# A change to a kernel

A Trainium2 kernel in raw Bass. Each change is traced through the code before it is run; then its result is given, and at the end why.

## The inputs

From the reference program:

~~~python
D_MODEL = 1024
BATCH = 1
SEQ = 512
DEPTH = 1
GRID_W = 64
CTX_LEN = 256
EPS = 1e-6
N_MOD = 6
F32 = jnp.float32
GLA_HEADS = 4
GLA_DK = 128
GLA_DV = 256
GLA_QK = GLA_HEADS * GLA_DK
GLA_V = GLA_HEADS * GLA_DV
GLA_RANK = 16
GLA_TAU = 16.0
GLA_CHUNK = 64
FNET_GROUPS = 4
FNET_WIDTH = D_MODEL
FNET_GROUP_DIM = FNET_WIDTH // FNET_GROUPS
SSD_INNER = 2 * D_MODEL
SSD_HEADDIM = 64
SSD_HEADS = SSD_INNER // SSD_HEADDIM
SSD_GROUPS = 4
SSD_STATE = 128
SSD_CONV = 5
SSD_CONV_DIM = SSD_INNER + 2 * SSD_GROUPS * SSD_STATE
SSD_CHUNK = 64
N_EXPERTS = 16
N_EXPERT_GROUPS = 4
EXPERTS_PER_GROUP = N_EXPERTS // N_EXPERT_GROUPS
TOP_K = 2
D_FF_EXPERT = 512
PROJ_SIZES = (
    GLA_QK,
    GLA_QK,
    GLA_V,
    GLA_V,
    GLA_RANK,
    GLA_RANK,
    FNET_WIDTH,
    SSD_INNER,
    SSD_CONV_DIM,
    SSD_HEADS,
    SSD_HEADS,
    D_MODEL,
    D_MODEL,
    D_MODEL,
)
D_IN_PROJ = sum(PROJ_SIZES)
kernel_name = 'hybrid_gla_fnet_ssd_moe_diffusion_trunk'
~~~

The reference program's inputs, by name, type and shape:

~~~text
x: float32 [1, 512, 1024]
c: float32 [1, 1024]
ctx: float32 [1, 256, 1024]
c_ctx: float32 [1024]
ada_w: float32 [1, 1024, 6144]
ada_b: float32 [1, 6144]
norm1_g: float32 [1, 1024]
norm2_g: float32 [1, 1024]
w_in: float32 [1, 1024, 12384]
gla_a_w: float32 [1, 2, 16, 512]
gla_a_b: float32 [1, 2, 512]
gla_norm_g: float32 [1, 256]
gla_proj: float32 [1, 1024, 1024]
fnet_proj: float32 [1, 1024, 1024]
ssd_conv_w: float32 [1, 5, 3072]
ssd_conv_b: float32 [1, 3072]
ssd_dt_bias: float32 [1, 2, 32]
ssd_a_log: float32 [1, 2, 32]
ssd_d: float32 [1, 32]
ssd_norm_g: float32 [1, 2048]
ssd_proj: float32 [1, 2048, 1024]
w_out: float32 [1, 1024, 1024]
router_w: float32 [1024, 16]
router_b: float32 [16]
exp_w1: float32 [1, 16, 1024, 512]
exp_w3: float32 [1, 16, 1024, 512]
exp_w2: float32 [1, 16, 512, 1024]
final_g: float32 [1024]
~~~

## The kernel

This version passes the check below. Parts that the changes do not touch are left out, as marked.

~~~python
from contextlib import ExitStack
import numpy as np
import concourse.bass as bass
from concourse import mybir
F32 = mybir.dt.float32
BF16 = mybir.dt.bfloat16
I32 = mybir.dt.int32
ALU = mybir.AluOpType
ACT = mybir.ActivationFunctionType
AX = mybir.AxisListType
P = 128
D = 1024
T = 512
C = 256
NT = C + T
KD = D // P
TL = T // P
TC = C // P
TT = TL + TC
EPS = 1e-6
N_MOD = 6
GRID_W = 64
GH, GDK, GDV = 4, 128, 256
GQK, GV, GR = GH * GDK, GH * GDV, 16
TAU = 16.0
SI, SHD, SH, SG, SN, SK = 2048, 64, 32, 4, 128, 5
HPG = SH // SG
GW = HPG * SHD
SGN = SG * SN
SCD = SI + 2 * SGN
NE, NG, EPG, FF = 16, 4, 4, 512
SIZES = (GQK, GQK, GV, GV, GR, GR, D, SI, SCD, SH, SH, D, D, D)
OFF = [sum(SIZES[:i]) for i in range(len(SIZES) + 1)]
Q0, K0, V0, R0, LR0, _, U0, Z0, X0, DT0, _, GA0, GB0, GC0, D_IN = OFF
B0, C0 = X0 + SI, X0 + SI + SGN
FG = D // 4
H = T // 2
E1 = H + 1
C1 = P + 1
NG4 = D // FG
BIG = 1e30
ROWS_A_TILE = 32
NQ = P // ROWS_A_TILE
HF = FF // NQ
DQ = D // NQ
XTILES = 2 * T // ROWS_A_TILE + NE + 4
def spans(sizes):
    at, out = 0, {}
    for name, n in sizes:
        out[name] = (at, at + n)
        at += n
    return out, at
COLS, NCOL = spans([("c", 2 * KD), ("ada_b", N_MOD * KD), ("norm1", KD), ("norm2", KD), ("a_b", 2 * GH),
                    ("gla_norm", GDV // P), ("conv_w", SCD // P * SK), ("conv_b", SCD // P), ("ssd_norm", SI // P)])
ROWS, NROW = spans([("dt_bias", 2 * SH), ("a_log", 2 * SH), ("ssd_d", SH), ("router_b", NE),
                    ("first16", NE), ("first4", NG), ("filled_tiles", T // ROWS_A_TILE - 1)])
SQ, NSQ = spans([("ident", P), ("upto", P), ("from", P), ("ones", P)])
def build(nc, a, out):
    with ExitStack() as ctx:
        def sem(name):
            return ctx.enter_context(nc.semaphore(name))
        W = 53100
        arena = ctx.enter_context(nc.sbuf_tensor("arena", [P, W], F32))
        psum = ctx.enter_context(nc.psum_tensor("psum", [P, 8 * 512], F32))
        top = [0]
        def view(off, dims):
            n = int(np.prod(dims))
            v = arena[:, off:off + n]
            if len(dims) == 1:
                return v
            names = "abcde"[:len(dims)]
            return v.rearrange(f"p ({' '.join(names)}) -> p {' '.join(names)}", **dict(zip(names, dims)))
        def alloc(*dims):
            off = top[0]
            top[0] += int(np.prod(dims))
            top[0] += top[0] % 2
            assert top[0] <= W, top[0]
            return view(off, dims)
        NS = 3
        ring = [alloc(8 * 512) for _ in range(NS)]
        col = alloc(NCOL)
        row = alloc(NROW)
# ... lines 83 to 86 left out
        NSM = 2 * SH + 3 * GR
        LRP = (2 * SH, 2 * SH + 2 * GR)
# ... lines 89 to 96 left out
        def c_(name):
            return col[:, COLS[name][0]:COLS[name][1]]
        def r_(name):
            return row[:, ROWS[name][0]:ROWS[name][1]]
        def s_(name):
            return sq[:, SQ[name][0]:SQ[name][1]]
        ident = s_("ident")
# ... lines 104 to 119 left out
        RAW = C + T + 8
        LAT = C + 6
# ... lines 122 to 124 left out
        BT = alloc(NT)
        CT = alloc(T)
# ... lines 127 to 134 left out
        NM = 4
        mm = [alloc(TL, P) for _ in range(NM)]
        S = [alloc(GW) for _ in range(2)]
# ... lines 138 to 207 left out
        g1row = alloc(D)
        g2q = alloc(DQ)
        XT = alloc(DQ // P, NQ, ROWS_A_TILE)
        assert top[0] <= phase_base
# ... lines 212 to 219 left out
        ra = alloc(TL, NE)
        rb = alloc(TL, NE)
        oh = [alloc(TL, NE) for _ in range(2)]
        slot_of = alloc(TL, NE)
        before = alloc(TL + 1, NE)
        cnt = alloc(NE)
        over = alloc(NE, T // ROWS_A_TILE - 1)
        ntile = alloc(NE)
        first_tile = alloc(NE + 2)
        first_tile_i = alloc(NE + 2).bitcast(I32)
        share = alloc(2, TL)
        xidx = alloc(2 * TL).bitcast(I32)
        xrow = alloc(D)
        sg = alloc(HF)
        hg = alloc(HF)
        heT = alloc(NQ, ROWS_A_TILE)
        ysb = alloc(2 * DQ)
        junk2 = xrow
        route_T = xrow[:, 0:T]
        wset0 = top[0]
        wmem = [[alloc(8 * 512) for _ in range(3)], ring,
                [view(phase_base, (8 * 512,)), view(phase_base + 8 * 512, (8 * 512,)), alloc(8 * 512)]]
        NW = len(wmem)
        w13 = [view(off, (2, KD, FF)) for off in (wset0, 0, phase_base)]
        yback = view(wset0, (2 * TL, D))
        v_off = gate_top + GH * T + GH * NT
        oT = view(v_off, (KD, T))
        zeros = yT[:, 0:2, :].rearrange("p a b -> p (a b)")
        slots = nc.dram_tensor("slots", [XTILES * ROWS_A_TILE, D], F32).ap()
# ... lines 249 to 252 left out
        def S_(name):
            if name not in made:
                made[name] = sem(name)
            return made[name]
# ... lines 257 to 260 left out
        def bank(key):
            b, n, _ = place[key]
            return psum[:, b * 512:(b + n) * 512]
        def is_full(key):
            return full[place[key][0]], place[key][2] + 1
        def is_free(key):
            return free[place[key][0]], place[key][2] + 1
        def open_(pe, key, n=1, lo=0, hi=8):
            b = nxt.get((lo, hi), lo)
            if b + n > hi:
                b = lo
            nxt[(lo, hi)] = b + n if b + n < hi else lo
            for o in dict.fromkeys(owner[b:b + n]):
                if o is not None:
                    pe.wait_ge(*is_free(o))
            assert key not in place, key
            place[key] = (b, n, turn[b])
            turn[b] += 1
            owner[b:b + n] = [key] * n
            return bank(key)
        strips = []
        aside_at = {}
        def strip(pe, pieces):
            n = len(strips)
            strips.append([pieces, None])
            pe.wait_ge(strip_in[n % NS], 16 * sum(len(strips[i][0]) for i in range(n % NS, n + 1, NS)))
            return ring[n % NS]
        def strip_used(key):
            strips[-1][1] = key
        def strip_over(n):
            key = strips[n][1]
            return (S_(key[1]), key[2]) if key[0] == "sem" else is_full(key)
        def w_cols(w, c0, n=512, r0=0, rows=D):
            return w[r0:r0 + rows, c0:c0 + n].rearrange("(k p) n -> p k n", p=P)
        def full_strip(pe, w, c0, n=512, r0=0, rows=D):
            k = rows // P
            slot = strip(pe, [(lambda s: s[:, 0:k * n].rearrange("p (k n) -> p k n", k=k), w_cols(w, c0, n, r0, rows))])
            return slot[:, 0:k * n].rearrange("p (k n) -> p k n", k=k)
        w_in = a["w_in"][0]
        ada_w = a["ada_w"][0]
        ORDER = ([0, 1, 2, 3, 4, 5], [1, 0, 5, 4, 3, 2])
        Z_FRONT = 11
        Z_STATES = (3, 3, 3, 2, 1, 1)
        side = [("v", 1, t) for t in range(TT)] + [("ga", m) for m in range(KD)]
        SIDE_AHEAD = len(side) * KD // (2 * GH) - TT
        SIDE_TURN = 2
        block = ctx.enter_context(nc.Block())
        ENG = 3
        def phase_end(eng, n):
            eng.drain().then_inc(S_("phase_done"), 1)
            eng.wait_ge(S_("phase_done"), ENG * n)
        def x_turn(pe, g, m, lo=0):
            pe.wait_ge(S_("xc_ready"), g * 4 + m + 1)
            for half in range(2):
                key = ("xtok", g, m, half)
                ps = open_(pe, key, 1, lo, 8)
                for t in range(3):
                    tt = half * 3 + t
                    ins = nc.tensor.transpose(ps[:, t * P:(t + 1) * P], xcT[:, tt * P:(tt + 1) * P], ident)
                ins.then_inc(is_full(key)[0], 1)
        def gla_z(pe, h, d):
            key = ("gz", h * 2 + d)
            ps = open_(pe, key, 2, 0, 2)
            for c0, c1 in ((0, T), (T, NT)):
                ins = nc.tensor.matmul(ps[:, c0:c1], aw[LRP[d]:LRP[d] + GR, h * P:(h + 1) * P],
                                       lr2[LRP[d]:LRP[d] + GR, c0:c1],
                                       start=True, stop=True)
            ins.then_inc(is_full(key)[0], 1)
        @block.tensor
        def _(pe):
            mmul = nc.tensor.matmul
            def project_T(slot, m, src, key, nctx=False, lo=0, hi=8):
                ps = open_(pe, key, 2 if nctx else 1, lo, hi)
                for k in range(KD):
                    ins = mmul(ps[:, 0:T], slot[:, k, m * P:(m + 1) * P], src[:, k, C:NT],
                               start=(k == 0), stop=(k == KD - 1))
                if nctx:
                    for k in range(KD):
                        ins = mmul(ps[:, T:T + C], slot[:, k, m * P:(m + 1) * P], src[:, k, 0:C],
                                   start=(k == 0), stop=(k == KD - 1))
                ins.then_inc(is_full(key)[0], 1)
            def project_tok(slot, n, src, t, key):
                ps = open_(pe, key)
                for k in range(KD):
                    ins = mmul(ps[:, 0:n], src[:, k, t * P:(t + 1) * P], slot[:, k, 0:n],
                               start=(k == 0), stop=(k == KD - 1))
                ins.then_inc(is_full(key)[0], 1)
# ... lines 348 to 402 left out
            def next_part(g, i):
                if g < SG:
                    B_part(g, i)
                    return
                if i == 0:
                    gc[0] = full_strip(pe, w_in, GC0)
                    open_(pe, ("gc", 0), 1, 2, 4)
                for k in range(KD * i // 7, KD * (i + 1) // 7):
                    ins = mmul(bank(("gc", 0))[:, :], gc[0][:, k, 0:P], hT[:, k, C:NT],
                               start=(k == 0), stop=(k == KD - 1))
                if i == 6:
                    ins.then_inc(is_full(("gc", 0))[0], 1)
            def project_C(g):
                project_T(bc[0], 1, hT, ("C", g), lo=0, hi=2)
                strip_used(("C", g))
                if g:
                    y_turn(g - 1)
# ... lines 420 to 446 left out
            def y_turn(g, hi=8):
                pe.wait_ge(S_("yz_ready"), (g + 1) * TL)
                for m in range(4):
                    key = ("yT", g, m)
                    ps = open_(pe, key, 1, 0, hi)
                    for c in range(TL):
                        ins = nc.tensor.transpose(ps[:, c * P:(c + 1) * P], yacc[:, c, m * P:(m + 1) * P], ident)
                    ins.then_inc(is_full(key)[0], 1)
# ... lines 455 to 482 left out
                def z_part(n):
                    for q in range(z_done[0], z_done[0] + n):
                        t, k = q // KD, q % KD
                        key = ("z", g, t)
                        if k == 0:
                            open_(pe, key, 1, 3 if t == TL - 1 else 2, 4)
                        ins = mmul(bank(key)[:, :], hT[:, k, (TC + t) * P:(TC + t + 1) * P], slot[:, k, :],
                                   start=(k == 0), stop=(k == KD - 1))
                        if k == KD - 1:
                            ins.then_inc(is_full(key)[0], 1)
                    z_done[0] += n
# ... lines 494 to 496 left out
                def rows_of(d, h):
                    key = ("R", g, d, h)
                    ps = open_(pe, key, 1, 0, 2)
                    hh = g * HPG + h
                    pe.wait_ge(*is_free(("acsT", d)))
                    ins = mmul(ps[:, :], selb[0:3 * SH, hh:hh + 1].to_broadcast([3 * SH, P]),
                               rowsT[0:3 * SH, d, :], start=True, stop=True)
                    ins.then_inc(is_full(key)[0], 1)
# ... lines 505 to 550 left out
            def ada_turn(s):
                pe.wait_ge(S_("ada_summed"), s - 3)
                for i in range(4):
                    m = (s - 4) * 4 + i
                    ins = mmul(bank(("mod2",))[:, m:m + 1], ada_acc[s % 2][:, i * P:(i + 1) * P], ones[:, 0:1],
                               start=True, stop=True)
                ins.then_inc(S_("ada_turned"), 1)
                if s == 11:
                    ins = mmul(bank(("mod2",))[:, 32:33], ones, ones[:, 0:1], start=True, stop=True)
                    ins.then_inc(is_full(("mod2",))[0], 1)
# ... lines 561 to 687 left out
            def branch(w, src, name):
                for j in range(2):
                    slot = full_strip(pe, w, j * 512)
                    for m in range(4):
                        key = (name, j * 4 + m)
                        ps = open_(pe, key)
                        for k in range(KD):
                            ins = mmul(ps[:, :], slot[:, k, m * P:(m + 1) * P], src[:, k, :],
                                       start=(k == 0), stop=(k == KD - 1))
                        ins.then_inc(is_full(key)[0], 1)
                    strip_used((name, j * 4 + 3))
# ... lines 699 to 702 left out
            def gate_half(c0, name, j):
                slot = full_strip(pe, w_in, c0 + j * 512)
                for m in range(4):
                    project_T(slot, m, hT, (name, j * 4 + m))
                    strip_used((name, j * 4 + m))
            def aside(name, pieces, used):
                n = len(strips)
                strips.append([pieces, used])
                aside_at[name] = (ring[n % NS], strip_in[n % NS],
                                  16 * sum(len(strips[i][0]) for i in range(n % NS, n + 1, NS)))
# ... lines 713 to 788 left out
            for name, c0 in (("g1", 2 * KD), ("g2", 5 * KD)):
                for j in range(2):
                    key = (name, j)
                    ps = open_(pe, key)
                    for i in range(4):
                        m = c0 + j * 4 + i
                        ins = mmul(ps[:, i * P:(i + 1) * P], mod[:, m, 0:1].to_broadcast([P, P]), ident,
                                   start=True, stop=True)
                    ins.then_inc(is_full(key)[0], 1)
# ... lines 798 to 802 left out
            for k in range(KD):
# ... lines 804 to 806 left out
                for t in range(TL):
                    ins = nc.tensor.transpose(ps[:, t * P:(t + 1) * P], yo[:, t, k * P:(k + 1) * P], ident)
                ins.then_inc(is_full(key)[0], 1)
            key = ("routeT",)
# ... lines 811 to 819 left out
            for t in range(TL):
                ins = mmul(ps[:, t * NE:(t + 1) * NE], route_T[0:NE, t * P:(t + 1) * P], ident[0:NE, 0:NE],
                           start=True, stop=True)
            ins.then_inc(is_full(key)[0], 1)
            pe.wait_ge(S_("picked"), 1)
            ps = open_(pe, ("rank",))
            picks = slot_of.rearrange("p t e -> p (t e)")
            mmul(ps[:, 0:TL * NE], mask[0], picks, start=True, stop=True)
            ins = mmul(ps[:, TL * NE:2 * TL * NE], ones, picks, start=True, stop=True)
            ins.then_inc(is_full(("rank",))[0], 1)
            R = ROWS_A_TILE
            psU = open_(pe, ("U",), 1, 1, 2)
            psX = open_(pe, ("X",), 1, 2, 3)
            psD = open_(pe, ("D",), 1, 3, 4)
            psH = open_(pe, ("H",), 1, 4, 5)
            def turn_x():
                for i in range(DQ // P):
                    ins = nc.tensor.transpose(psX[:, i * P:(i + 1) * P], xrow[:, i * P:(i + 1) * P], ident)
                ins.then_inc(S_("x_turned"), 1)
            def up(p, j):
                pe.wait_ge(S_("x_ready"), j + 1)
                pe.sem_inc(S_("pe_passed"), 1)
                for k in range(KD):
                    for q in range(NQ):
                        ins = mmul(psU[q * R:(q + 1) * R, 0:2 * HF], XT[:, k % 2, k // 2, :],
                                   w13[p][:, :, k, q * HF:(q + 1) * HF], start=(k == 0), stop=(k == KD - 1))
                ins.then_inc(S_("u_full"), 1)
            def turns(j):
                pe.wait_ge(S_("xrow_in"), j * 16 + 32)
                pe.sem_inc(S_("pe_passed"), 1)
                turn_x()
                pe.wait_ge(S_("he_ready"), j + 1)
                pe.sem_inc(S_("pe_passed"), 1)
                nc.tensor.transpose(psH[:, 0:P], hg, ident).then_inc(S_("h_turned"), 1)
            def down(p, j):
                w2 = wmem[p][2].rearrange("p (k n) -> p k n", k=NQ)
                pe.wait_ge(S_("y_ready"), j + 1)
                pe.sem_inc(S_("pe_passed"), 1)
                pe.wait_ge(S_("heT_ready"), j + 1)
                pe.sem_inc(S_("pe_passed"), 1)
                for k in range(NQ):
                    for q in range(NQ):
                        ins = mmul(psD[q * R:(q + 1) * R, 0:DQ], heT[:, k, :],
                                   w2[:, k, q * DQ:(q + 1) * DQ], start=(k == 0), stop=(k == NQ - 1))
                ins.then_inc(S_("down_full"), 1)
            def expert(e, p, arrived):
                at = lambda i: first_tile_i[0:1, i:i + 1] if isinstance(e, int) else first_tile_i[0:1, bass.ds(i, 1)]
                lo = pe.value_load(at(e), min_val=0, max_val=XTILES)
                hi = pe.value_load(at(e + 1), min_val=1, max_val=XTILES)
                pe.wait_ge(S_("w_in%d" % p), arrived)
                pe.sem_inc(S_("pe_passed"), 1)
                with pe.Fori(lo, hi) as j:
                    up(p, j)
                    turns(j)
                    down(p, j)
            pe.wait_ge(S_("xrow_in"), 16)
            turn_x()
            pe.wait_ge(S_("tiles_known"), 1)
            with pe.Fori(0, NE // NW) as trio:
                for p in range(NW):
                    expert(trio * NW + p, p, trio * 48 + 48)
            expert(NE - 1, 0, NE // NW * 48 + 48)
        @block.sync
        def _(sp):
            sp.dma_start(col, a["cols"]).then_inc(S_("cols_in"), 16)
            for n, (pieces, _) in enumerate(strips):
                if n >= NS:
                    sp.wait_ge(*strip_over(n - NS))
                for dst, src in pieces:
                    sp.dma_start(dst(ring[n % NS]), src).then_inc(strip_in[n % NS], 16)
                if n == 0:
                    sp.dma_start(row, a["rows"]).then_inc(S_("rows_in"), 16)
            sp.wait_ge(S_("phase_done"), ENG * 4)
            def weights(e, p, names):
                for name in names:
                    src = a[name][0, e] if isinstance(e, int) else a[name][0, bass.ds(e, 1), :, :].rearrange("o r n -> (o r) n")
                    k = FF // P if name == "exp_w2" else KD
                    i = ("exp_w1", "exp_w3", "exp_w2").index(name)
                    sp.dma_start(wmem[p][i].rearrange("p (k n) -> p k n", k=k), src.rearrange("(k p) n -> p k n", p=P))\
                        .then_inc(S_("w_in%d" % p), 16)
            UP, DOWN = ("exp_w1", "exp_w3"), ("exp_w2",)
# ... lines 901 to 907 left out
            def renew(e, p):
                used = sp.value_load(first_tile_i[0:1, e - 2:e - 1] if isinstance(e, int) else first_tile_i[0:1, bass.ds(e - 2, 1)],
                                     min_val=1, max_val=XTILES)
                sp.wait_ge(S_("u_full"), used)
                weights(e, p, UP)
                sp.wait_ge(S_("down_full"), used)
                weights(e, p, DOWN)
            with sp.Fori(1, NE // NW) as trio:
                for p in range(NW):
                    renew(trio * NW + p, p)
# ... lines 918 to 924 left out
        def _(act):
            run = nc.scalar.activation
            n_ = [0]
            def step(ins):
                n_[0] += 1
                ins.then_inc(S_("act_step"), 1)
                act.wait_ge(S_("act_step"), n_[0])
# ... lines 932 to 953 left out
            for s in range(4):
                key = ("modrow", s)
                act.wait_ge(*is_full(key))
                run(modrow[0:2, s * 512:(s + 1) * 512], bank(key)[0:2, :], ACT.Copy).then_inc(is_free(key)[0], 1)
            act.wait_ge(S_("modA1"), 1)
            for k in range(KD):
# ... lines 960 to 971 left out
            run(lr2[2 * SH:NSM, C:NT], ps[2 * SH:NSM, 0:T], ACT.Copy)
            run(lr2[2 * SH:NSM, 0:C], ps[2 * SH:NSM, T:NT], ACT.Copy).then_inc(is_free(key)[0], 1)
            act.wait_ge(S_("dt_negabs"), 1)
            run(tmpd[1], tmpd[1], ACT.Exp).then_inc(S_("dt_exp"), 1)
            act.wait_ge(S_("dt_w"), 1)
            run(wend, dt, ACT.Ln).then_inc(S_("dt_ln"), 1)
            def raw_evac(key, rn):
                if rn >= 2:
                    act.wait_ge(S_("conv_done"), rn - 1)
                act.wait_ge(*is_full(key))
                ps = bank(key)
                dst = raw[rn % 2]
                if key[0] != "C":
                    step(run(dst[:, 2:2 + C], ps[:, T:T + C], ACT.Copy))
                run(dst[:, LAT:LAT + T], ps[:, 0:T], ACT.Copy).then_inc(is_free(key)[0], 1)
            act.wait_ge(S_("raw_zero"), 1)
            raw_evac(("B", 0), 0)
# ... lines 989 to 993 left out
            for d in range(2):
                act.wait_ge(*is_full(("acsT", d)))
                ps = bank(("acsT", d))
                ps = ps.bitcast(BF16)
                run(rowsT[0:3 * SH, d, :], ps[0:3 * SH, 0:T], ACT.Copy).then_inc(is_free(("acsT", d))[0], 1)
            def yT_evac(g):
                if g == 0:
                    act.wait_ge(S_("x_zeroed"), 16)
                for m in range(4):
                    key = ("yT", g, m)
                    act.wait_ge(*is_full(key))
                    blk = g * 4 + m
                    run(yT[:, blk, :], bank(key)[:, :], ACT.Identity, scale=c_("ssd_norm")[:, blk:blk + 1],
                        bias=0.0).then_inc(is_free(key)[0], 1)
            for g in range(SG):
# ... lines 1009 to 1028 left out
                def xtok_evac(m):
                    if g:
                        act.wait_ge(S_("xw_ready"), g * 10)
                        act.wait_ge(S_("xdt_ready"), g * 2)
                        act.wait_ge(S_("y_started"), g)
                    for half in range(2):
                        key = ("xtok", g, m, half)
                        act.wait_ge(*is_full(key))
                        ps = bank(key)
                        run(xtok[:, half * 3:half * 3 + 3, m * P:(m + 1) * P],
                                 ps[:, 0:3 * P].rearrange("p (t n) -> p t n", t=3), ACT.Copy).then_inc(is_free(key)[0], 1)
                if g:
                    raw_evac(("B", g), g * 6)
# ... lines 1042 to 1046 left out
                for m in range(4):
                    raw_evac(("x", g, m), g * 6 + 2 + m)
                    if m == 0:
                        for half in range(2):
# ... lines 1051 to 1054 left out
                            run(Btok[:, half * 3:half * 3 + 3, :], bank(key)[:, 0:3 * P].rearrange("p (t n) -> p t n", t=3),
                                ACT.Copy).then_inc(is_free(key)[0], 1)
                    else:
                        xtok_evac(m - 1)
                    silu_conv("x", m, g * 6 + 2 + m)
                def z_silu(t):
                    key = ("z", g, t)
                    act.wait_ge(*is_full(key))
                    if g:
                        act.wait_ge(S_("yz_squared"), g * 4)
                    run(sz[:, t, :], bank(key)[:, :], ACT.Silu).then_inc(is_free(key)[0], 1)
# ... lines 1066 to 1082 left out
            def gates(name, m0=0, m1=KD):
                for m in range(m0, m1):
                    act.wait_ge(*is_full((name, m)))
                    ps = bank((name, m))
                    run(gateT[:, m, :], ps[:, :], ACT.Sigmoid).then_inc(is_free((name, m))[0], 1)
# ... lines 1088 to 1090 left out
            ps = bank(("rrow",))
            run(rrow, ps[:, :], ACT.Copy).then_inc(is_free(("rrow",))[0], 1)
            gates("gc", 4)
            phase_end(act, 2)
            for d in range(2):
                act.dma_start(aw[LRP[d]:LRP[d] + GR, :], a["gla_a_w"][0, d]).then_inc(S_("aw_in"), 16)
            for m in range(4):
                act.wait_ge(*is_full(("q", m)))
                ps = bank(("q", m))
                run(qT[:, m, :], ps[:, :], ACT.Copy).then_inc(is_free(("q", m))[0], 1)
            for m in range(4):
                act.wait_ge(*is_full(("k", m)))
                ps = bank(("k", m))
                run(kT[:, m, 0:C], ps[:, T:NT], ACT.Copy)
                run(kT[:, m, C:NT], ps[:, 0:T], ACT.Copy).then_inc(is_free(("k", m))[0], 1)
            def side_evac(key):
                act.wait_ge(*is_full(key))
                dst = vtok[:, key[2], key[1] * 512:(key[1] + 1) * 512] if key[0] == "v" else gateT[:, key[1], :]
                run(dst, bank(key)[:, :], ACT.Copy).then_inc(is_free(key)[0], 1)
            def log_sigmoid(n):
                act.wait_ge(S_("gz_negabs"), n + 1)
                run(eb, eb, ACT.Exp).then_inc(S_("gz_exp"), 1)
                act.wait_ge(S_("gz_w"), n + 1)
                run(wb, wb, ACT.Ln).then_inc(S_("gz_ln"), 1)
# ... lines 1115 to 1117 left out
            for n in range(8):
# ... lines 1119 to 1126 left out
                for half in range(2):
# ... lines 1128 to 1130 left out
                    run(ekT[:, half * 3:half * 3 + 3, :], ps[:, 0:3 * P].rearrange("p (t n) -> p t n", t=3),
                             ACT.Copy).then_inc(is_free(key)[0], 1)
                if n < 7:
                    log_sigmoid(n + 1)
# ... lines 1135 to 1176 left out
            for g in range(NG4):
                for name, dst in (("ue", ueT), ("uo", uoT)):
                    key = (name, g)
                    act.wait_ge(*is_full(key))
                    n = E1 if name == "ue" else H
                    run(dst[:, g, :], bank(key)[:, 0:n], ACT.Copy).then_inc(is_free(key)[0], 1)
            act.wait_ge(*is_full(("ue_mid",)))
            run(ue_mid[0:NG4, :], bank(("ue_mid",))[0:NG4, 0:E1], ACT.Copy).then_inc(is_free(("ue_mid",))[0], 1)
            gates("gb", 4)
            for r in range(2):
                act.wait_ge(*is_full(("Ao", r)))
                run(Ao[:, r, :], bank(("Ao", r))[:, :], ACT.Copy).then_inc(is_free(("Ao", r))[0], 1)
            for r in range(3):
                act.wait_ge(*is_full(("Ae", r)))
                n = P if r < 2 else 1
                dst = Ae[:, r, :] if r < 2 else Ae_mid[0:1, :]
                run(dst.rearrange("p (i c) -> p i c", i=2),
                    bank(("Ae", r))[0:n, :].rearrange("p (i c) -> p i c", i=2)[:, :, 0:2 * C1], ACT.Copy)\
                    .then_inc(is_free(("Ae", r))[0], 1)
            for g in range(NG4):
                act.wait_ge(*is_full(("fo", g)))
                run(fyO[:, g, :], bank(("fo", g))[:, 0:E1], ACT.Copy).then_inc(is_free(("fo", g))[0], 1)
            for g in range(NG4 + 1):
                act.wait_ge(*is_full(("fe", g)))
                n, dst = (P, fyE[:, g, :]) if g < NG4 else (NG4, fyE0[0:NG4, :])
                run(dst, bank(("fe", g))[0:n, 0:E1], ACT.Copy).then_inc(is_free(("fe", g))[0], 1)
            phase_end(act, 4)
            act.dma_start(xr, a["x"][0].rearrange("(t p) d -> p t d", p=P)).then_inc(S_("xr_in"), 16)
# ... lines 1205 to 1214 left out
            run(small[:, 16:16 + TL], small[:, 8:8 + TL], ACT.Sqrt).then_inc(S_("x1_std"), 1)
            for k in range(KD):
                act.wait_ge(*is_full(("h2T", k)))
                ps = bank(("h2T", k))
                run(h2T[:, k, :], ps[:, :], ACT.Identity, scale=modA[:, 2, k:k + 1],
                         bias=mod[:, 3 * KD + k, 0:1]).then_inc(is_free(("h2T", k))[0], 1)
            act.wait_ge(*is_full(("routeT",)))
            run(route_T[0:NE, :], bank(("routeT",))[0:NE, :], ACT.Copy).then_inc(is_free(("routeT",))[0], 1)
            act.wait_ge(*is_full(("route",)))
            ps = bank(("route",))
            run(score, ps[:, 0:TL * NE].rearrange("p (t e) -> p t e", t=TL), ACT.Sigmoid).then_inc(is_free(("route",))[0], 1)
            act.wait_ge(S_("tiles_known"), 1)
            n = act.value_load(first_tile_i[0:1, NE:NE + 1], min_val=1, max_val=XTILES)
            with act.Fori(0, n) as j:
                act.wait_ge(S_("u_full"), j + 1)
                run(sg, bank(("U",))[:, 0:HF], ACT.Silu).then_inc(S_("g_ready"), 1)
                act.wait_ge(S_("h_turned"), j + 1)
                run(heT.rearrange("p q r -> p (q r)"), bank(("H",))[:, 0:P], ACT.Copy).then_inc(S_("heT_ready"), 1)
            for t in range(TL):
                act.wait_ge(S_("x2_ready"), t + 1)
                if t:
                    act.wait_ge(S_("x2_ss"), t)
                run(junk2, xr[:, t, :], ACT.Square, accum_out=small[:, 32 + t:33 + t]).then_inc(S_("x2_ss"), 1)
            act.wait_ge(S_("x2_var"), 1)
            run(small[:, 48:48 + TL], small[:, 40:40 + TL], ACT.Sqrt).then_inc(S_("x2_std"), 1)
            act.wait_ge(S_("x2_rstd"), 1)
            act.wait_ge(S_("x2_rowed"), TL)
            for t in range(TL // 2, TL):
                run(yo[:, t, :], yo[:, t, :], ACT.Copy, scale=small[:, 24 + t:25 + t]).then_inc(S_("out_ready_act"), 1)
        @block.vector
        def _(dve):
            v = nc.vector
            n_ = [0]
            def step(ins):
                n_[0] += 1
                ins.then_inc(S_("dve_step"), 1)
                dve.wait_ge(S_("dve_step"), n_[0])
            def ada_sum(s):
                slot, acc = ada_slot[s % 2], ada_acc[s % 2]
                dve.wait_ge(S_("ada_in%d" % (s % 2)), 16 * ((s - 4) // 2 + 1))
                if s >= 6:
                    dve.wait_ge(S_("ada_turned"), s - 5)
                c = c_("c")
                step(v.tensor_scalar(acc, slot[:, 0, :], c[:, 0:1], None, ALU.mult))
                for k in range(1, KD):
                    ins = v.scalar_tensor_tensor(acc, slot[:, k, :], c[:, 2 * k:2 * k + 1], acc, ALU.mult, ALU.add)
                    if k < KD - 1:
                        step(ins)
                ins.then_inc(S_("ada_summed"), 1)
            def rstd(dst, ss, var, std, n, width, name_ss, cnt, name_var, name_std):
                dve.wait_ge(S_(name_ss), cnt)
                v.tensor_scalar(var, ss, 1.0 / width, EPS, ALU.mult, ALU.add).then_inc(S_(name_var), 1)
                dve.wait_ge(S_(name_std), 1)
                v.reciprocal(dst, std).then_inc(S_(name_std.replace("std", "rstd")), 1)
                dve.wait_ge(S_(name_std.replace("std", "rstd")), 1)
# ... lines 1270 to 1548 left out
            def merge(gate_name, name, tmp):
                for m in range(KD):
                    if gate_name == "ga":
                        dve.wait_ge(S_("ga_ready"), m + 1)
                    else:
                        dve.wait_ge(*is_free((gate_name, m)))
                    key = (name, m)
                    dve.wait_ge(*is_full(key))
                    ps = bank(key)
                    v.tensor_tensor(tmp, ps[:, :], gateT[:, m, :], ALU.mult).then_inc(is_free(key)[0], 1)
                    dve.wait_ge(*is_free(key))
                    step(v.tensor_tensor(mT[:, m, :], mT[:, m, :], tmp, ALU.add))
# ... lines 1561 to 1635 left out
            G = TL * NG
# ... lines 1637 to 1648 left out
            def first_max(dst, src, weights, n, red, tmp):
                step(v.tensor_reduce(red, src, AX.X, ALU.max))
                step(v.tensor_tensor(tmp, src, red.unsqueeze(2).to_broadcast([P, TL, n]), ALU.is_equal))
                step(v.tensor_tensor(tmp, tmp, weights.unsqueeze(1).to_broadcast([P, TL, n]), ALU.mult))
                step(v.tensor_reduce(red, tmp, AX.X, ALU.max))
                step(v.tensor_tensor(dst, tmp, red.unsqueeze(2).to_broadcast([P, TL, n]), ALU.is_equal))
# ... lines 1655 to 1675 left out
            for t in range(TL):
                step(v.tensor_tensor(before[:, t + 1, :], before[:, t, :], ps[:, (TL + t) * NE:(TL + t + 1) * NE],
                                     ALU.add))
            step(v.tensor_tensor(over, before[:, TL, :].unsqueeze(2).to_broadcast([P, NE, T // ROWS_A_TILE - 1]),
                                 r_("filled_tiles").unsqueeze(1).to_broadcast([P, NE, T // ROWS_A_TILE - 1]), ALU.is_gt))
            step(v.tensor_reduce(ntile, over, AX.X, ALU.add))
            step(v.tensor_scalar(ntile, ntile, 1.0, None, ALU.add))
            step(v.memset(first_tile, 0.0))
            step(v.tensor_tensor_scan(first_tile[:, 1:NE + 1], ones[:, 0:NE], ntile, 0.0, ALU.mult, ALU.add))
            v.tensor_copy(first_tile_i, first_tile).then_inc(S_("tiles_known"), 1)
            step(v.tensor_scalar(cnt, first_tile[:, 0:NE], float(ROWS_A_TILE), -1.0, ALU.mult, ALU.add))
            v.tensor_tensor(slot_of, ps[:, 0:TL * NE].rearrange("p (t e) -> p t e", t=TL), before[:, 0:TL, :],
                            ALU.add).then_inc(is_free(("rank",))[0], 1)
# ... lines 1689 to 1695 left out
            R = ROWS_A_TILE
            psU, psX, psD = bank(("U",)), bank(("X",)), bank(("D",))
            dve.wait_ge(S_("x1_ss"), TL)
            v.memset(ysb, 0.0).then_inc(S_("y_ready"), 1)
            by_turn = lambda x: x.rearrange("p (q i) -> p i q", i=DQ // P).unsqueeze(3).to_broadcast([P, DQ // P, NQ, R])
            A2 = by_turn(modA[:, 2, :])
            B2 = by_turn(mod[:, 3 * KD:4 * KD, 0])
            def modulate_x(n):
                dve.wait_ge(S_("x_turned"), n)
                v.tensor_tensor(XT, psX[:, 0:DQ].rearrange("p (i q r) -> p i q r", q=NQ, r=R), A2, ALU.mult).then_inc(S_("x_scaled"), 1)
                dve.wait_ge(S_("x_scaled"), n)
                v.tensor_tensor(XT, XT, B2, ALU.add).then_inc(S_("x_ready"), 1)
            modulate_x(1)
            n = dve.value_load(first_tile_i[0:1, NE:NE + 1], min_val=1, max_val=XTILES)
            with dve.Fori(0, n) as j:
                dve.wait_ge(S_("g_ready"), j + 1)
                v.tensor_tensor(hg, sg, psU[:, HF:2 * HF], ALU.mult).then_inc(S_("he_ready"), 1)
                modulate_x(j + 2)
                dve.wait_ge(S_("down_full"), j + 1)
                dve.wait_ge(S_("y_sent"), j * 16 + 16)
                v.tensor_tensor(ysb[:, bass.ds((j & 1) * DQ, DQ)], psD[:, 0:DQ], g2q, ALU.mult).then_inc(S_("y_ready"), 1)
            for t in range(TL):
                dve.wait_ge(S_("y_back%d" % t), 32)
                step(v.scalar_tensor_tensor(xr[:, t, :], yback[:, t, :], share[:, 0, t:t + 1], xr[:, t, :],
                                            ALU.mult, ALU.add))
                v.scalar_tensor_tensor(xr[:, t, :], yback[:, TL + t, :], share[:, 1, t:t + 1], xr[:, t, :],
                                       ALU.mult, ALU.add).then_inc(S_("x2_ready"), 1)
            rstd(small[:, 24:24 + TL], small[:, 32:32 + TL], small[:, 40:40 + TL], small[:, 48:48 + TL], TL, D,
                 "x2_ss", TL, "x2_var", "x2_std")
            dve.wait_ge(S_("x2_rowed"), 2)
            v.tensor_scalar(yo[:, 0, :], yo[:, 0, :], small[:, 24:25], None, ALU.mult).then_inc(S_("out_ready"), 1)
            v.tensor_scalar(yo[:, 1, :], yo[:, 1, :], small[:, 25:26], None, ALU.mult).then_inc(S_("out_ready"), 1)
        @block.gpsimd
        def _(pool):
            R = ROWS_A_TILE
            pool.wait_ge(S_("zeros_made"), 1)
            pool.dma_start(slots.rearrange("(n p) d -> p n d", p=P),
                           zeros.unsqueeze(1).to_broadcast([P, XTILES * R // P, D])).then_inc(S_("x_zeroed"), 16)
            g_ = nc.gpsimd
            heads = lambda x: x.rearrange("p (h q) -> p h q", h=HPG)
            pool.wait_ge(S_("rows_in"), 16)
            pool.wait_ge(S_("steps_ready"), 1)
# ... lines 1738 to 1741 left out
                def make_xw(d, i):
                    if i >= 2:
                        pool.wait_ge(*is_full(("kv", g, d, i - 2)))
                    elif g or d:
                        pool.wait_ge(*is_full(("kv", g if d else g - 1, 1 - d, 4)))
                    t = ORDER[d][i]
                    hs = d * SH + g * HPG
                    g_.tensor_tensor(heads(xw[i % 2]), heads(xtok[:, t, :]),
                                     wend[:, t, hs:hs + HPG].unsqueeze(2).to_broadcast([P, HPG, SHD]),
                                     ALU.mult).then_inc(S_("xw_ready"), 1)
                def make_xdt(d):
                    if g or d:
                        pool.wait_ge(*is_full(("y", g if d else g - 1, 1 - d)))
                    hs = d * SH + g * HPG
                    for c in range(TL):
                        ins = g_.tensor_tensor(heads(xdt[:, c, :]), heads(xtok[:, TC + c, :]),
                                               dt[:, TC + c, hs:hs + HPG].unsqueeze(2).to_broadcast([P, HPG, SHD]),
                                               ALU.mult)
                    ins.then_inc(S_("xdt_ready"), 1)
# ... lines 1761 to 1793 left out
            for g in range(NG4):
                pool.indirect_dma_start(pm[:, g, :], None, a["fnet_proj"][0],
                                        bass.IndirectOffsetOnAxis(mirror[:, g:g + 1], 0)).then_inc(S_("p_mirrored"), 16)
            pool.wait_ge(S_("x_zeroed"), 16)
            pool.wait_ge(S_("slots_known"), 2)
            pool.wait_ge(S_("x1_normed"), TL)
            for i in range(2):
                for t in range(TL):
                    pool.indirect_dma_start(slots[:, :],
                                            bass.IndirectOffsetOnAxis(xidx[:, i * TL + t:i * TL + t + 1], 0),
                                            yo[:, t, :], None).then_inc(S_("x_sent"), 16)
            pool.wait_ge(S_("x_sent"), 16 * 2 * TL)
            pool.wait_ge(S_("x1_ss"), TL)
            quarters = lambda rows: slots[rows, :].rearrange("r (q c) -> q r c", q=NQ)
            pool.dma_start(xrow[:, 0:DQ], quarters(slice(0, R))).then_inc(S_("xrow_in"), 16)
            def send_y(rows, half):
                pool.dma_start(quarters(rows), ysb[:, half]).then_inc(S_("y_sent"), 16)
            pool.wait_ge(S_("y_ready"), 1)
            send_y(slice((XTILES - 1) * R, XTILES * R), slice(DQ, 2 * DQ))
            pool.wait_ge(S_("x_turned"), 1)
            pool.dma_start(xrow[:, 0:DQ], quarters(slice(R, 2 * R))).then_inc(S_("xrow_in"), 16)
            n = pool.value_load(first_tile_i[0:1, NE:NE + 1], min_val=1, max_val=XTILES - 2)
            with pool.Fori(0, n) as j:
                pool.wait_ge(S_("x_turned"), j + 2)
                pool.dma_start(xrow[:, 0:DQ], quarters(bass.ds(j * R + 2 * R, R))).then_inc(S_("xrow_in"), 16)
                pool.wait_ge(S_("y_ready"), j + 2)
                send_y(bass.ds(j * R, R), bass.ds((j & 1) * DQ, DQ))
            pool.wait_ge(S_("y_sent"), n * 16 + 16)
            pool.sem_inc(S_("pool_passed"), 1)
            for t in range(TL):
                for i in range(2):
                    pool.indirect_dma_start(yback[:, i * TL + t, :], None, slots[:, :],
                                            bass.IndirectOffsetOnAxis(xidx[:, i * TL + t:i * TL + t + 1], 0))\
                        .then_inc(S_("y_back%d" % t), 16)
            pool.wait_ge(S_("frow_in"), 16)
            for t in range(TL):
                pool.wait_ge(S_("x2_ready"), t + 1)
                g_.tensor_tensor(yo[:, t, :], xr[:, t, :], frow, ALU.mult).then_inc(S_("x2_rowed"), 1)
            pool.wait_ge(S_("xrow_in"), n * 16 + 32)
def grid_positions():
    t = np.arange(T)
    quarter = D // 4
    freqs = np.exp(-np.log(10000.0) * np.arange(quarter, dtype=np.float32) / quarter).astype(np.float32)
    ar = (t // GRID_W).astype(np.float32)[:, None] * freqs
    ac = (t % GRID_W).astype(np.float32)[:, None] * freqs
    return np.concatenate([np.sin(ar), np.cos(ar), np.sin(ac), np.cos(ac)], axis=-1).astype(np.float32)
def constants():
    i = np.arange(P)
    squares = np.concatenate([np.eye(P), i[:, None] <= i[None, :], i[:, None] >= i[None, :], np.ones((P, P))], axis=1)
    k = np.arange(T)
    h = np.arange(T // 2)
# ... lines 1845 to 1848 left out
    return {
        "squares": squares.astype(np.float32),
        "sel": np.tile(np.eye(SH), (3, 1)).astype(np.float32),
# ... lines 1852 to 1856 left out
def kernel(**inputs):
    import concourse.bacc as bacc
    from concourse.bass_utils import run_bass_kernel_spmd
    v = {k: np.asarray(x) for k, x in inputs.items()}
    f = np.float32
    def blocks(x):
        return np.ascontiguousarray(x.reshape(-1, P).T)
    both = np.stack([v["c"][0].reshape(KD, P), v["c_ctx"].reshape(KD, P)], axis=1).reshape(2 * KD, P).T
    conv_w = v["ssd_conv_w"][0].T.reshape(SCD // P, P, SK).transpose(1, 0, 2).reshape(P, -1)
    cols = np.concatenate([both, blocks(v["ada_b"][0]), blocks(v["norm1_g"][0]), blocks(v["norm2_g"][0]),
                           blocks(v["gla_a_b"][0].reshape(-1)), blocks(v["gla_norm_g"][0]), conv_w,
                           blocks(v["ssd_conv_b"][0]), blocks(v["ssd_norm_g"][0])], axis=1)
    rows = np.concatenate([v["ssd_dt_bias"][0].reshape(-1), v["ssd_a_log"][0].reshape(-1), v["ssd_d"][0],
                           v["router_b"], np.arange(NE, 0, -1, dtype=f), np.arange(NG, 0, -1, dtype=f),
                           ROWS_A_TILE * np.arange(1, T // ROWS_A_TILE, dtype=f)])
    arrays = {"cols": cols, "rows": np.broadcast_to(rows, (P, NROW)), "final_row": np.broadcast_to(v["final_g"], (P, D))}
    gate_rows = np.concatenate([v["ada_b"][0][2 * D:3 * D], v["ada_b"][0][5 * D:6 * D]])
    arrays["gate_rows"] = np.broadcast_to(gate_rows, (P, 2 * D))
# ... lines 1875 to 1880 left out
    aps = {k: nc.dram_tensor(f"{k}_d", x.shape, mybir.dt.from_np(x.dtype), kind="ExternalInput").ap()
           for k, x in arrays.items()}
    out = nc.dram_tensor("out_d", (1, T, D), F32, kind="ExternalOutput").ap()
# ... lines 1884 to 1887 left out
~~~

## The check

Each version is built for the chip and then run in the instruction-level simulator with its race detector on. The run must end, and the outputs must be finite and agree with the reference within bounds. A version can fail by a data race, a semaphore race, a deadlock, NaN or inf, wrong values, a read of memory that it has not written, or a refusal by the build. The simulator fills memory that was never written with NaN and refuses most reads of bytes that still belong to an earlier tile. The race detector takes semaphore waits and drains, with what follows from them, as order. Queue order serves between TensorE's matmuls and transposes, except in the row-tile case below; on another engine it does not order a compute instruction's write after an earlier compute instruction's read, whatever the distance. It also counts as data races, when nothing orders them, two engines on one PSUM bank and 32-partition quadrant, reads included; two matmuls from different row tiles of one tiling mode into one bank and quadrant; and two Pool instructions in which different Q7 cores both read or both write the same 16 partitions, the cores being counted from each operand's start partition. A wait on an engine's compute instruction covers its earlier compute instructions. Most reads of SBUF or PSUM bytes last written under another tensor's name are refused, padding included.

## Change 1, to the kernel above

~~~diff
--- before.py
+++ after.py
@@ -43,7 +43,9 @@
 NQ = P // ROWS_A_TILE
 HF = FF // NQ
 DQ = D // NQ
-XTILES = 2 * T // ROWS_A_TILE + NE + 4
+BATCH = 2
+RING = 2 * BATCH
+XTILES = 2 * T // ROWS_A_TILE + NE + 4 * BATCH
 def spans(sizes):
     at, out = 0, {}
     for name, n in sizes:
@@ -229,11 +231,12 @@
         first_tile_i = alloc(NE + 2).bitcast(I32)
         share = alloc(2, TL)
         xidx = alloc(2 * TL).bitcast(I32)
-        xrow = alloc(D)
+        xrow = alloc(RING * DQ)
         sg = alloc(HF)
         hg = alloc(HF)
+        xq = alloc(DQ)
         heT = alloc(NQ, ROWS_A_TILE)
-        ysb = alloc(2 * DQ)
+        ysb = alloc(RING * DQ)
         junk2 = xrow
         route_T = xrow[:, 0:T]
         wset0 = top[0]
@@ -834,7 +837,7 @@
             psH = open_(pe, ("H",), 1, 4, 5)
             def turn_x():
                 for i in range(DQ // P):
-                    ins = nc.tensor.transpose(psX[:, i * P:(i + 1) * P], xrow[:, i * P:(i + 1) * P], ident)
+                    ins = nc.tensor.transpose(psX[:, i * P:(i + 1) * P], xq[:, i * P:(i + 1) * P], ident)
                 ins.then_inc(S_("x_turned"), 1)
             def up(p, j):
                 pe.wait_ge(S_("x_ready"), j + 1)
@@ -845,7 +848,7 @@
                                    w13[p][:, :, k, q * HF:(q + 1) * HF], start=(k == 0), stop=(k == KD - 1))
                 ins.then_inc(S_("u_full"), 1)
             def turns(j):
-                pe.wait_ge(S_("xrow_in"), j * 16 + 32)
+                pe.wait_ge(S_("xq_ready"), j + 2)
                 pe.sem_inc(S_("pe_passed"), 1)
                 turn_x()
                 pe.wait_ge(S_("he_ready"), j + 1)
@@ -872,7 +875,7 @@
                     up(p, j)
                     turns(j)
                     down(p, j)
-            pe.wait_ge(S_("xrow_in"), 16)
+            pe.wait_ge(S_("xq_ready"), 1)
             turn_x()
             pe.wait_ge(S_("tiles_known"), 1)
             with pe.Fori(0, NE // NW) as trio:
@@ -1224,12 +1227,21 @@
             ps = bank(("route",))
             run(score, ps[:, 0:TL * NE].rearrange("p (t e) -> p t e", t=TL), ACT.Sigmoid).then_inc(is_free(("route",))[0], 1)
             act.wait_ge(S_("tiles_known"), 1)
-            n = act.value_load(first_tile_i[0:1, NE:NE + 1], min_val=1, max_val=XTILES)
+            n = act.value_load(first_tile_i[0:1, NE:NE + 1], min_val=1, max_val=XTILES - 4)
+            def x_row(j):
+                act.wait_ge(S_("xrow_in"), (j // BATCH) * (16 * BATCH) + 16 * BATCH)
+                run(xq, xrow[:, bass.ds((j & (RING - 1)) * DQ, DQ)], ACT.Copy).then_inc(S_("xq_ready"), 1)
+            act.wait_ge(S_("xrow_in"), 16 * BATCH)
+            run(xq, xrow[:, 0:DQ], ACT.Copy).then_inc(S_("xq_ready"), 1)
+            act.wait_ge(S_("x_turned"), 1)
+            run(xq, xrow[:, DQ:2 * DQ], ACT.Copy).then_inc(S_("xq_ready"), 1)
             with act.Fori(0, n) as j:
                 act.wait_ge(S_("u_full"), j + 1)
                 run(sg, bank(("U",))[:, 0:HF], ACT.Silu).then_inc(S_("g_ready"), 1)
                 act.wait_ge(S_("h_turned"), j + 1)
                 run(heT.rearrange("p q r -> p (q r)"), bank(("H",))[:, 0:P], ACT.Copy).then_inc(S_("heT_ready"), 1)
+                act.wait_ge(S_("x_turned"), j + 2)
+                x_row(j + 2)
             for t in range(TL):
                 act.wait_ge(S_("x2_ready"), t + 1)
                 if t:
@@ -1712,8 +1724,8 @@
                 v.tensor_tensor(hg, sg, psU[:, HF:2 * HF], ALU.mult).then_inc(S_("he_ready"), 1)
                 modulate_x(j + 2)
                 dve.wait_ge(S_("down_full"), j + 1)
-                dve.wait_ge(S_("y_sent"), j * 16 + 16)
-                v.tensor_tensor(ysb[:, bass.ds((j & 1) * DQ, DQ)], psD[:, 0:DQ], g2q, ALU.mult).then_inc(S_("y_ready"), 1)
+                dve.wait_ge(S_("y_sent"), (j // BATCH) * (16 * BATCH) + 16 * BATCH)
+                v.tensor_tensor(ysb[:, bass.ds((j & (RING - 1)) * DQ, DQ)], psD[:, 0:DQ], g2q, ALU.mult).then_inc(S_("y_ready"), 1)
             for t in range(TL):
                 dve.wait_ge(S_("y_back%d" % t), 32)
                 step(v.scalar_tensor_tensor(xr[:, t, :], yback[:, t, :], share[:, 0, t:t + 1], xr[:, t, :],
@@ -1804,21 +1816,35 @@
                                             yo[:, t, :], None).then_inc(S_("x_sent"), 16)
             pool.wait_ge(S_("x_sent"), 16 * 2 * TL)
             pool.wait_ge(S_("x1_ss"), TL)
-            quarters = lambda rows: slots[rows, :].rearrange("r (q c) -> q r c", q=NQ)
-            pool.dma_start(xrow[:, 0:DQ], quarters(slice(0, R))).then_inc(S_("xrow_in"), 16)
-            def send_y(rows, half):
-                pool.dma_start(quarters(rows), ysb[:, half]).then_inc(S_("y_sent"), 16)
+            quarters = lambda tile: slots[bass.ds(tile * R, R), :].rearrange("r (q c) -> q r c", q=NQ)
+            part = lambda ring, tile: ring[:, bass.ds((tile & (RING - 1)) * DQ, DQ)]
+            def load_x(b):
+                for i in range(BATCH):
+                    pool.dma_start(part(xrow, b * BATCH + i), quarters(b * BATCH + i)).then_inc(S_("xrow_in"), 16)
+            def send_y(b):
+                for i in range(BATCH):
+                    pool.dma_start(quarters(b * BATCH + i), part(ysb, b * BATCH + i)).then_inc(S_("y_sent"), 16)
+            load_x(0)
             pool.wait_ge(S_("y_ready"), 1)
-            send_y(slice((XTILES - 1) * R, XTILES * R), slice(DQ, 2 * DQ))
-            pool.wait_ge(S_("x_turned"), 1)
-            pool.dma_start(xrow[:, 0:DQ], quarters(slice(R, 2 * R))).then_inc(S_("xrow_in"), 16)
-            n = pool.value_load(first_tile_i[0:1, NE:NE + 1], min_val=1, max_val=XTILES - 2)
-            with pool.Fori(0, n) as j:
-                pool.wait_ge(S_("x_turned"), j + 2)
-                pool.dma_start(xrow[:, 0:DQ], quarters(bass.ds(j * R + 2 * R, R))).then_inc(S_("xrow_in"), 16)
-                pool.wait_ge(S_("y_ready"), j + 2)
-                send_y(bass.ds(j * R, R), bass.ds((j & 1) * DQ, DQ))
-            pool.wait_ge(S_("y_sent"), n * 16 + 16)
+            for i in range(RING):
+                if i == BATCH:
+                    pool.wait_ge(S_("y_sent"), 16 * BATCH)
+                pool.dma_start(slots[(XTILES - 1 - i) * R:(XTILES - i) * R, :].rearrange("r (q c) -> q r c", q=NQ),
+                               ysb[:, i * DQ:(i + 1) * DQ]).then_inc(S_("y_sent"), 16)
+            pool.wait_ge(S_("xrow_in"), 16 * BATCH)
+            load_x(1)
+            n = pool.value_load(first_tile_i[0:1, NE:NE + 1], min_val=NE, max_val=XTILES - 3 * BATCH)
+            nb = (n + (BATCH - 1)) // BATCH
+            with pool.Fori(0, nb - 1) as b:
+                pool.wait_ge(S_("xq_ready"), b * BATCH + BATCH)
+                pool.wait_ge(S_("xrow_in"), b * (16 * BATCH) + 2 * 16 * BATCH)
+                load_x(b + 2)
+                pool.wait_ge(S_("y_ready"), b * BATCH + BATCH + 1)
+                pool.wait_ge(S_("y_sent"), b * (16 * BATCH) + 2 * 16 * BATCH)
+                send_y(b)
+            pool.wait_ge(S_("y_ready"), n + 1)
+            send_y(nb - 1)
+            pool.wait_ge(S_("y_sent"), nb * (16 * BATCH) + 2 * 16 * BATCH)
             pool.sem_inc(S_("pool_passed"), 1)
             for t in range(TL):
                 for i in range(2):
@@ -1829,7 +1855,7 @@
             for t in range(TL):
                 pool.wait_ge(S_("x2_ready"), t + 1)
                 g_.tensor_tensor(yo[:, t, :], xr[:, t, :], frow, ALU.mult).then_inc(S_("x2_rowed"), 1)
-            pool.wait_ge(S_("xrow_in"), n * 16 + 32)
+            pool.wait_ge(S_("xrow_in"), nb * (16 * BATCH) + 16 * BATCH)
 def grid_positions():
     t = np.arange(T)
     quarter = D // 4
~~~

### Trace

1. The diff in order.
 - Constants: BATCH=2, RING=4, XTILES goes 52 → 56.
 - Allocations: `xrow` stays 1024 words, `xq` is 256 new words, `ysb` grows 512 → 1024.
 - TensorE: `turn_x` reads `xq`; its waits move from `xrow_in` to `xq_ready`.
 - ScalarE: two copies `xrow`→`xq` before the loop and one in each trip.
 - VectorE: the `y_sent` threshold goes by batches, and the `ysb` slot is `j & 3`.
 - Pool: loads and stores go in pairs, with new initial stores, loop count, final store and final waits.

2. Space and shapes. Growth is 768 words, 3 KiB; the total depends on left-out allocations and cannot be formed. The zero fill uses 56*32/128 = 14 repeats, exact. `xrow` is still D wide, so `junk2 = xrow` and `route_T` fit. The new ScalarE operands are fp32 SBUF [128, 256], legal.

3. Tile bounds. 1024 picks over 16 experts give at most 32+16 = 48 tiles. With n=48, nb=24, loads reach batch 24, tiles 48 and 49; stores reach tile 47. The initial stores write tiles 55 down to 52. All lie within 56 and apart from the scattered rows.

4. Can `xrow_in` be met by mixed increments? `load_x(0)` brings 32, Pool waits 32, `load_x(1)` brings 64. Trip b waits 32b+64 before `load_x(b+2)`, so one batch is complete before the next is issued. ScalarE waits `(j // BATCH) * 32 + 32`: tiles 0, 1 at 32, tiles 2, 3 at 64. Each threshold is a whole batch, so the mixing hazard of two DMAs sharing a semaphore is closed.

5. Reuse of `xrow` slots. At b=0, `load_x(2)` writes slots 0 and 1 after `xq_ready` ≥ 2, the copies of tiles 0 and 1. At b=5, batch 7 writes slots 2 and 3 after 12 copies, which include tiles 10 and 11. Ordered.

6. `xq` reuse. Copy 1 precedes turn 1. Copy 2 waits `x_turned` 1. In trip j, copy j+3 waits `x_turned` j+2, and TensorE's turn j+2 waits `xq_ready` j+2. Each write follows the transpose of the preceding content. `psX` is protected by `x_ready` j+1 in `up` before the next turn.

7. `ysb`. The memset gives `y_ready`=1. Initial stores 0, 1 bring `y_sent` to 32, Pool waits, stores 2, 3 bring 64. VectorE trips 0, 1 wait 32 and write slots 0, 1; trips 2, 3 wait 64 and write slots 2, 3. Trip 4 waits 96, the full `send_y(0)`, and writes slot 0. In Pool trip b, `y_ready` 2b+3 covers both tiles, and `y_sent` 32b+64 precedes the next store.

8. Does the final `send_y(nb-1)` race with a `y_sent` wait? It lacks the loop's preceding `y_sent` wait, but follows `y_ready` n+1. By then VectorE has passed its last threshold, 32nb, and Pool's loop waits are also past. The final wait is 32nb+64, exactly all stores. With n=17, nb=9, the extra tile 17 sends an old `ysb` slot; that slot is finite, is not being written, and its tile is not gathered. The load of tile 17 was waited for at b=7 (32*7+64 = 288, batches 0 to 8).

9. Deadlock? Trip b needs copies through 2b+2, which use batches already loaded by trip b−1. `load_x(b+2)` is issued before waiting for y tile 2b+1. ScalarE first needs tile 2b+4 in trip 2b+2. VectorE trip 2b+4 needs `send_y(b)`, which follows its trip 2b+1. No cycle appears.

10. Last trip and exit. For n=17, loads are batches 0 to 9, and `xrow_in` ends at 320. ScalarE trip 16 calls `x_row(18)` and waits 9*32+32 = 320. For n=18, nb=9, trip 17 copies tile 19, also at 320. So all loads have landed before ScalarE leaves the loop; a DMA write against `junk2` is closed.

11. Who observes the last copy? ScalarE makes n+2 copies. TensorE waits `xq_ready` at 1, then `j + 2` up to n+1. Pool's largest `xq_ready` wait is 2(nb−2)+2 = 2nb−2, at most n−1. Copy n+2 is therefore never waited for. It reads `xrow[:, ((n+1) & 3) * 256 ...]`.

12. What writes those bytes next? Straight after the ScalarE loop come `act.wait_ge(S_("x2_ready"), t + 1)` and `run(junk2, xr[:, t, :], ACT.Square, ...)`. At t=0 this writes all 1024 columns of `xrow`, whatever slot the last copy reads. The wait on `x2_ss` starts only at t=1, and concerns squares, not the copy.

13. Does `x2_ready` reach copy n+2 indirectly? VectorE's first `x2_ready` follows `y_back0`, which follows Pool's `y_sent` wait, then `y_ready` n+1, then VectorE's last `down_full` n and `modulate_x(n+1)`. `x_turned` n+1 leads back to `xq_ready` n+1, the copy before the last. `down` also waits `heT_ready` n, but that ScalarE copy is issued before `x_row(n+1)`; covering earlier instructions does not cover this later one. `g_ready` n is earlier still. No chain includes copy n+2.

14. Does the ScalarE queue close it? The Trainium skill describes that queue as strict FIFO, and notes that back-to-back ACTIVATEs overlap; the check gives a write no order after an earlier same-engine read at any distance. The printed tail has no drain or self-wait between the two. Formerly `xrow` was read by TensorE here, so this read-then-write pair is new. It occurs for every n.

15. Remaining places. `load_x(0)` now covers the former `route_T` columns, but `slots_known` follows rank work that TensorE does after its routing reads, and `x1_ss` covers the earlier junk writes. The final Pool `xrow_in` wait, 32nb+32, equals the load total.

16. Weighing. Batches, rings and counts close. The unobserved last `xrow`→`xq` copy followed by the `junk2` square is an unordered pair on every schedule by the check's rule. The values would probably be right, since the last `xq` is unused, so the forecast is a data race on `xrow`. Doubt remains over whether runtime `//` builds, the unseen space total, and whether leaving `Fori` synchronises the engine.

Verdict before the run: it fails with a data race (chance of passing: 18 in 100).

### Result

The version failed with a data race.

~~~text
RaceCondition: Single-core race (core 0)
WRITE(arena) without proper synchronization with prior op READ(arena) which is Activation instruction #625, but this WRITE is only synchronized with Activation instructions through #624.
Prior Instruction I-5256 : ACT Activation out=[dt.float32@arena_set+35146:[[53100, 128], [1, 256]]] in=[dt.float32@arena_set:R[Activation_tmp_5254][[53100, 128], [1, 256]], 0, 1, 0] func=ActivationFunctionType.Copy  update:S[xq_ready]++1
Current Instruction I-5260 : ACT Activation wait:S[x2_ready]>=1 out=[dt.float32@arena_set+33866:[[53100, 128], [1, 1024]], dt.float32@arena_set+14422:[[53100, 128], [1, 1]]] in=[dt.float32@arena_set+14454:[[53100, 128], [1, 1024]], 0, 1, 0] func=ActivationFunctionType.Square  update:S[x2_ss]++1
~~~

## Trying a fix

Steps 11 to 14 found this. Activation #625, I-5256, is copy n+2: its output 35146 is `xq`, and it increments `xq_ready`. I-5260 writes 1024 columns of `xrow` from 33866, synchronised only through #624. ScalarE must await `xq_ready` n+2 before the squares.

~~~diff
--- before.py
+++ after.py
@@ -1243,4 +1243,5 @@
                 act.wait_ge(S_("x_turned"), j + 2)
                 x_row(j + 2)
+            act.wait_ge(S_("xq_ready"), n + 2)
             for t in range(TL):
                 act.wait_ge(S_("x2_ready"), t + 1)
~~~

Two copies before the loop and n inside it make exactly n+2 increments, so the wait ends and orders every `xrow` read before the first square. The last copy needs only `x_turned` n+1 and loads already issued, so no cycle arises. Waits on runtime counts already stand after Pool's loop. No space changes. The remaining risk is a later race or wrong value in the tail that the first message hid. Chance of passing: 90 in 100.

The patched version passed the check.

The passing run confirms that the wait orders the last copy before the squares, that n + 2 can be reached, and that the check finds no second fault behind it; the patched version was not run on a chip. One reason given before the run was too strong: for odd n, `x_turned` n+1 does not show that the load of tile n+1 is already issued. Pool issues that load in its last trip, after waits that reach only `xq_ready` n-1 and `y_ready` n-2, so there is still no cycle. The patch cures the fault. It keeps all of the change and gives up only the overlap of the last copy with the first square. No other printed place needs mending.

## Why change 1 failed

The deciding rule comes from the check: queue order on ScalarE does not order a write after an earlier read, so the write needs a wait or a drain that covers the copy. Before the change TensorE read `xrow`, and the `x_turned` chain ordered those reads before the squares.

For a chip the checker alone objects: the Trainium skill calls ScalarE's queue strict FIFO, and no turn reads the last `xq`.

The trace in hindsight. Steps 11 to 14 decided it, and they hold: the count against the largest waits, the alias `junk2`, the chain that stops one instruction short, and the queue rule. Step 15 leaned on left-out lines for what `slots_known` follows. The runs settle the doubts of step 16: the runtime `//` and the space total got through the build, and leaving `Fori` gave no order between the two instructions. The patched version adds only the wait, so the closures on rings, batches and deadlock stand in the simulator.

To carry over. When prefetch copies move onto an engine that later reuses their source as scratch, count the copies against the largest wait on their semaphore; a copy made past the last consumer must be covered before the scratch write, by a wait on its own completion, by a wait on a later compute instruction of that engine, or by a drain.
